# A change to a kernel

A Trainium2 kernel in raw Bass. Each change is traced through the code before it is run; then its result is given, and at the end why.

## The inputs

From the reference program:

~~~python
D_MODEL = 2048
BATCH = 1
SEQ = 512
DEPTH = 1
A_HEADS = 8
A_HEAD_DIM = 64
A_V_DIM = 2 * A_HEAD_DIM
A_WIDTH = A_HEADS * A_V_DIM
B_HEADS = 8
B_Q_LORA = 512
B_KV_LORA = 512
B_NOPE = 128
B_ROPE = 64
B_V_DIM = 128
B_WIDTH = B_HEADS * B_V_DIM
N_BRANCH = 2
ROPE_THETA = 10000.0
NORM_EPS = 1e-6
SUBLN_EPS = 1e-5
Q_BLOCK = 128
A_Q_COLS = A_HEADS * 2 * A_HEAD_DIM
A_K_COLS = A_HEADS * 2 * A_HEAD_DIM
A_V_COLS = A_WIDTH
A_G_COLS = A_WIDTH
B_CQ_COLS = B_Q_LORA
B_CKV_COLS = B_KV_LORA
B_KR_COLS = B_ROPE
B_G_COLS = B_WIDTH
MERGE_COLS = N_BRANCH * D_MODEL
_SIZES = [A_Q_COLS, A_K_COLS, A_V_COLS, A_G_COLS, B_CQ_COLS, B_CKV_COLS, B_KR_COLS, B_G_COLS, MERGE_COLS]
IN_COLS = sum(_SIZES)
SPLIT_POINTS = [int(v) for v in np.cumsum(_SIZES)[:-1]]
kernel_name = "hybrid_diffattn_mla_gated_encoder"
_drawn_inputs = setup_inputs
def setup_inputs(seed: int = 0) -> dict:
    key = jax.random.key(seed)
    ks = jax.random.split(key, 20)
    f32 = jnp.float32
    nrm = lambda k, shape, fan_in: jax.random.normal(k, shape, f32) * (fan_in ** -0.5)
    gain = lambda k, shape: 1.0 + 0.02 * jax.random.normal(k, shape, f32)
    x = jax.random.normal(ks[0], (BATCH, SEQ, D_MODEL), f32)
    offsets = jax.random.randint(ks[1], (BATCH, 1), 0, 1024, dtype=jnp.int32)
    positions = (jnp.arange(SEQ, dtype=jnp.int32)[None, :] + offsets).astype(jnp.int32)
    return {
        "x": x,
        "positions": positions,
        "norm_g": gain(ks[2], (DEPTH, D_MODEL)),
        "w_in": nrm(ks[3], (DEPTH, D_MODEL, IN_COLS), D_MODEL),
        "lam_q1": 0.1 * jax.random.normal(ks[4], (DEPTH, A_HEAD_DIM), f32),
        "lam_k1": 0.1 * jax.random.normal(ks[5], (DEPTH, A_HEAD_DIM), f32),
        "lam_q2": 0.1 * jax.random.normal(ks[6], (DEPTH, A_HEAD_DIM), f32),
        "lam_k2": 0.1 * jax.random.normal(ks[7], (DEPTH, A_HEAD_DIM), f32),
        "a_subln_g": gain(ks[8], (DEPTH, A_V_DIM)),
        "w_oa": nrm(ks[9], (DEPTH, A_WIDTH, D_MODEL), A_WIDTH),
        "q_norm_g": gain(ks[10], (DEPTH, B_Q_LORA)),
        "w_uq": nrm(ks[11], (DEPTH, B_Q_LORA, B_HEADS * (B_NOPE + B_ROPE)), B_Q_LORA),
        "kv_norm_g": gain(ks[12], (DEPTH, B_KV_LORA)),
        "w_ukv": nrm(ks[13], (DEPTH, B_KV_LORA, B_HEADS * (B_NOPE + B_V_DIM)), B_KV_LORA),
        "w_ob": nrm(ks[14], (DEPTH, B_WIDTH, D_MODEL), B_WIDTH),
        "w_out": nrm(ks[15], (DEPTH, D_MODEL, D_MODEL), D_MODEL),
        "final_g": gain(ks[16], (D_MODEL,)),
    }
def setup_inputs(seed=0):
    import zlib
    import numpy as np
    out = dict(_drawn_inputs(seed))
    spreads = {}
    factors = {'norm_g': 5.261,
     'lam_k1': 6.959,
     'lam_q2': 7.335,
     'lam_k2': 2.81,
     'a_subln_g': 8.0,
     'q_norm_g': 8.0,
     'kv_norm_g': 8.0,
     'final_g': 2.904}
    for name, (base, spread) in spreads.items():
        noise = np.random.default_rng([zlib.crc32(name.encode()), seed]).standard_normal(out[name].shape)
        drawn = base * np.exp(spread * noise) if base else spread * noise
        out[name] = __import__('jax').numpy.asarray(drawn.astype(out[name].dtype))
    for name, factor in factors.items():
        out[name] = (out[name] * factor).astype(out[name].dtype)
    return out
~~~

## The kernel

This version passes the check below. Parts that the changes do not touch are left out, as marked.

~~~python
import math
from collections import namedtuple
from contextlib import ExitStack
import concourse.bass as bass
from concourse import mybir
F32 = mybir.dt.float32
F32R = mybir.dt.float32r
I32 = mybir.dt.int32
ALU = mybir.AluOpType
ACT = mybir.ActivationFunctionType
AX_X = mybir.AxisListType.X
P = 128
SEQ, D_MODEL = 512, 2048
TOK = SEQ // P
KT = D_MODEL // P
# ... lines 16 to 18 left out
LT = LORA // P
AQ, AK, AV, AG = 0, 1024, 2048, 3072
CQ, CKV, KR, BG, MG = 4096, 4608, 5120, 5184, 6208
A_SCALE = A_DIM ** -0.5
# ... lines 23 to 26 left out
SLOTS = 4
# ... lines 28 to 48 left out
HALF_T, HALF_K = SEQ // 2, KT // 2
M_GROUPS, GROUP = 5, 1024
OUT_G = M_GROUPS
M_RAW, M_HI = 6, 3
# ... lines 53 to 67 left out
def merge_steps():
# ... lines 69 to 73 left out
    n_merge = len(steps) - sum(len(ks) for _, _, ks in OUT_PASSES)
    turn = [0] * M_RAW
    free = [0] * OWN_RAW + [HALF_K + V_SPLIT] * (M_RAW - OWN_RAW)
    for st in steps:
# ... lines 78 to 83 left out
        st.raw = min(slots, key=lambda slot: free[slot])
        turn[st.raw] += 1
        st.landed, st.free_at = 32 * turn[st.raw], free[st.raw]
        free[st.raw] = st.n + 1
# ... lines 88 to 91 left out
MERGE, N_MERGE = merge_steps()
OUT0, N_ALL = N_MERGE, len(MERGE)
# ... lines 94 to 96 left out
def end_of(kind, g):
    return max(st.n for st in MERGE if st.kind == kind and st.g == g) + 1
FIRST_END = [end_of("X", g) for g in range(M_GROUPS + 1)]
SECOND_END = [end_of("Y", g) for g in range(M_GROUPS + 1)]
SHARED_END = max(st.n for st in MERGE[:N_MERGE] if st.raw >= OWN_RAW) + 1
# ... lines 102 to 105 left out
UNIT_PAIR = [0, 1, 2, 3, 4, 5, 6, 7, 4, 5, 6, 7, 0, 1, 2, 3]
UNIT_BANK = [2, 3, 4, 5, 6, 7, 4, 5, 6, 7, 4, 5, 6, 7, 4, 5]
EARLY_UNITS = 6
TURN_X_AT = {0: (6,), 1: (7,), 2: (8, 9, 10, 11), 3: (12, 13, 14, 15)}
RAW_AT, SUMS_AT, S12_LO_AT, S34_LO_AT = 4, 5, 6, 7
S12_HI_AT, S34_HI_AT, STORE_A21_AT = 5, 6, 4
C_SQUARE_AT, C_SCALE_AT, C_VAR_AT = (8, 9, 12, 13), (11, 12, 15, 16), (10, 14)
TURN_2_STEP = 2
TWO_PI_1 = 6.28125
# ... lines 115 to 123 stand in the diff
PI_DOWN = 3.1415925
FINAL_STORES = [(1, "last", slice(3 * SEQ, 4 * SEQ)), (2, "start", slice(0, MID))]
X_PARTS = [(0, slice(0, D_MODEL // 2)), (0, slice(D_MODEL // 2, D_MODEL)), (1, slice(0, D_MODEL // 2)),
           (1, slice(D_MODEL // 2, D_MODEL)), (2, slice(0, D_MODEL)), (3, slice(0, D_MODEL))]
X_SPLIT = 2
X_HOME = [2, 3, 0, 1]
HALF_PIECE = SEQ
# ... lines 131 to 147 left out
def hybrid_encoder(nc, x, positions, norm_g, w_in, lam_q1, lam_k1, lam_q2, lam_k2, a_subln_g, w_oa,
                   q_norm_g, w_uq, kv_norm_g, w_ukv, w_ob, w_out, final_g, consts, out):
    ctx = ExitStack()
    with ctx:
# ... lines 152 to 157 left out
        h_hi = at("h_hi", 0, [P, KT, SEQ], F32R)
        h_lo = at("h_lo", 32, [P, KT, SEQ], F32R)
        h_raw = at("h_raw", 32, [P, KT, SEQ])
        spare = at("spare", 0, [P, KT, SEQ])
        h_raw1 = at("h_raw1", 144, [P, KT, HALF_T])
# ... lines 163 to 165 left out
        s12_raw = at("s12_raw", 96, [P, HALF_K, 2, HALF_T])
        s12_lo = at("s12_lo", 96, [P, HALF_K, 2, HALF_T], F32R)
        s12_hi = at("s12_hi", 112, [P, HALF_K, 2, HALF_T], F32R)
# ... lines 169 to 194 left out
        part = at("part", 192, [P, TOK, SEQ])
# ... lines 196 to 255 left out
        g_in = small[:, 0:KT]
# ... lines 257 to 275 left out
        duo = [ctx.enter_context(nc.psum_tensor(f"duo{i}", [P, 2 * SEQ], F32)) for i in range(4)]
        bank = [duo[i // 2][:, (i % 2) * SEQ:(i % 2 + 1) * SEQ] for i in range(8)]
# ... lines 278 to 292 left out
        landed = [sem(f"landed{i}") for i in range(SLOTS)]
# ... lines 294 to 307 left out
        x_turned, h_hi_ready, h_lo_ready, h_raw_ready = (
            sem("x_turned"), sem("h_hi_ready"), sem("h_lo_ready"), sem("h_raw_ready"))
# ... lines 310 to 313 left out
        m_lo_first = sem("m_lo_first")
# ... lines 315 to 317 left out
        m_in = [sem(f"m_in{i}") for i in range(M_RAW)]
        m_first, m_sum = sem("m_first"), sem("m_sum")
        m_hi_ready, m_lo_ready, m_used = sem("m_hi_ready"), sem("m_lo_ready"), sem("m_used")
# ... lines 321 to 374 left out
        def raw_of(st, p0, p1):
            if st.n >= OUT0:
                return blocks(o_raw, o_spare, o_spare2, st, p0, p1)
            return blocks(m_raw, spare, h_raw, st, p0, p1)
# ... lines 379 to 382 left out
        def hi_of(st, p0, p1):
            own = o_hi[st.hi] if st.n >= OUT0 else m_hi[:, st.hi, :]
            return own[:, p0 * SEQ:p1 * SEQ].rearrange("p (a b) -> p a b", b=HALF_T)
# ... lines 386 to 394 left out
        def _(sp):
            def load(piece, parts):
# ... lines 397 to 399 left out
                for dst, src in parts:
                    sp.dma_start(dst, src).then_inc(landed[piece.slot], 16)
            def rows(w, r0, n, col, width):
                return w[0, r0 * P:(r0 + n) * P, bass.ds(col, width)].rearrange("(k p) c -> p k c", p=P)
            def block_piece(piece, w, r0, col):
                raw = w_raw[:, piece.slot, :].rearrange("p (k c) -> p k c", k=8)
# ... lines 406 to 421 left out
            def up_pieces(h, odd):
                piece = Piece(B0, h, B_STEPS)
                width = B_NOPE + B_ROPE
                if odd:
                    raw = w_raw[:, piece.slot, 0:HALF_PIECE].rearrange("p (k c) -> p k c", k=LT)
                    load(piece, [(raw[:, 2 * j:2 * j + 2, :], rows(w_uq, 2 * j, 2, h * width, B_NOPE))
                                 for j in range(2)])
                else:
                    raw = w_raw[:, piece.slot, :].rearrange("p (k c) -> p k c", k=LT)
# ... lines 431 to 433 left out
                raw = w_raw[:, piece.slot, 0:HALF_PIECE].rearrange("p (k c) -> p k c", k=LT)
                load(piece, [(raw[:, 2 * j:2 * j + 2, :], rows(w_ukv, 2 * j, 2, h * (2 * P), P))
                             for j in range(2)])
            def value_piece(g, half):
                piece = Piece(C0 + VB_STEP + 2 * g + half)
                raw = w_raw[:, piece.slot, :].rearrange("p (k h c) -> p k h c", k=2, h=4)
# ... lines 440 to 454 left out
            def merge_piece(n):
# ... lines 456 to 458 left out
                if st.kind in ("C", "L"):
# ... lines 460 to 462 left out
                    for dst, src in parts:
                        sp.dma_start(dst, src).then_inc(m_in[st.raw], 16)
# ... lines 465 to 477 left out
                for dst, src in parts:
                    sp.dma_start(dst, src).then_inc(m_in[st.raw], 16)
            def y_piece(i):
# ... lines 481 to 483 left out
                raw = w_raw[:, piece.slot, :].rearrange("p (k c) -> p k c", k=2)
# ... lines 485 to 511 left out
            for i, (t, cols) in enumerate(X_PARTS):
                if i == X_SPLIT + 2:
                    merge_piece(0)
                    with nc.allow_non_contiguous_dma("gains by partition"):
                        sp.dma_start(g_in, norm_g[0, :].rearrange("(t p) -> p t", p=P)).then_inc(g_in_in, 16)
# ... lines 517 to 527 left out
            sp.dma_start(h_raw[:, 0:HALF_K, HALF_T:SEQ], a21_d.rearrange("p (k c) -> p k c", c=HALF_T)).then_inc(a21_moved, 16)
# ... lines 529 to 548 left out
            for s in range(2):
                piece = Piece(C0 + KR_STEP + s)
                raw = w_raw[:, piece.slot, :].rearrange("p (k c) -> p k c", k=8)
# ... lines 552 to 627 left out
        def _(act):
            def split_hi(piece, cols=2 * HALF_PIECE):
                act.wait_ge(landed[piece.slot], (piece.turn + 1) * 32)
                act.activation(w_hi[:, piece.slot, 0:cols], w_raw[:, piece.slot, 0:cols], ACT.Copy
                               ).then_inc(hi_ready, 1)
            def proj_split_hi(dst, src, piece_end, n_use, use_sem):
# ... lines 634 to 636 left out
                act.activation(dst, src, ACT.Copy).then_inc(proj_hi, 1)
            def pt_hi_a(head, t):
                act.wait_ge(p_turned, tile_no(head, t))
                act.activation(pt_hi_whole[:, :, t * P:(t + 1) * P],
                               TR[:, :].rearrange("p (k c) -> p k c", k=TOK), ACT.Copy).then_inc(pt_hi_ready, 1)
            def pt_hi(head, t, src):
# ... lines 643 to 645 left out
                act.activation(pt[:, 0, :, (t % 2) * P:(t % 2 + 1) * P],
                               src[:, :].rearrange("p (k c) -> p k c", k=TOK), ACT.Copy).then_inc(pt_hi_ready, 1)
            def exp_a(head, t):
                act.wait_ge(bias_ready, tile_no(head, t))
                for m in range(2):
                    b = 2 * (t % 2) + m
                    last = act.activation(e[:, t % 2, m, :], e[:, t % 2, m, :], ACT.Exp, bias=nm[:, b:b + 1],
                                          scale=A_SCALE, accum_out=sums[:, b:b + 1])
# ... lines 654 to 665 left out
            def v_hi_a(head):
# ... lines 667 to 669 left out
                act.activation(v_hl[:, 0, :, :], v_raw[:, :, :], ACT.Copy).then_inc(v_hi_ready, 1)
            def v_hi_b(H):
                act.wait_ge(v_in, H * 16 + 16)
                act.wait_ge(pv_done, H * 2 - HEADS)
                act.activation(v_hl[:, 0, :, :], vb_raw[:, :, :], ACT.Copy).then_inc(v_hi_ready, 1)
            def keep_vb(j):
# ... lines 676 to 686 left out
                act.activation(vb_keep[:, t, :], SC[2 + j % 2][:, :], ACT.Copy).then_inc(v_kept, 1)
                act.wait_ge(v_kept, TOK + j + 1)
                act.dma_start(v_d[t * P:(t + 1) * P, g * SEQ:(g + 1) * SEQ], vb_keep[:, t, :]).then_inc(v_out[t % 2], 16)
            def c_hi_of(i):
                act.wait_ge(c_turned, i + 1)
                act.activation(c_hi[:, i, :], bank[C_TURN_BANK[i]][:, :], ACT.Copy,
                               scale=(g_kv, g_q)[i // LT][:, i % LT:i % LT + 1]).then_inc(c_hi_ready, 1)
            def rope_tables():
# ... lines 695 to 698 left out
                act.activation(cos_t[:, :], eg[:, :], ACT.Sin, scale=-1.0, bias=half_pi).then_inc(trig_ready, 1)
# ... lines 700 to 709 left out
            def merge_hi(n):
                st = MERGE[n]
                if st.kind in ("X", "Y"):
                    act.wait_ge(m_sum, st.sums)
                else:
                    act.wait_ge(m_in[st.raw], st.landed)
                if n == OUT0:
                    act.wait_ge(y_read, TOK * 7)
                elif n == OUT0 + 1:
                    act.wait_ge(used, Y_END - 2)
                elif n == OUT0 + 2:
                    act.wait_ge(used, Y_END)
                elif n == N_ALL - 1:
                    act.wait_ge(m_used, MID_END)
# ... lines 724 to 729 stand in the diff
                if n >= M_HI:
                    act.wait_ge(m_used, n - (M_HI - 1))
                act.activation(hi_of(st, 2 * half, 2 * half + 2), raw_of(st, 2 * half, 2 * half + 2), ACT.Copy
                               ).then_inc(m_hi_ready, 1)
            def unit_hi(i):
                act.wait_ge(x_turned, i + 1)
                half = slice(0, HALF_T) if i < 8 else slice(HALF_T, SEQ)
                for j in range(2):
                    k = 2 * UNIT_PAIR[i] + j
                    last = act.activation(h_hi[:, k, half], bank[UNIT_BANK[i]][:, j * HALF_T:(j + 1) * HALF_T], ACT.Copy,
                                          scale=g_in[:, k:k + 1])
                last.then_inc(h_hi_ready, 1)
            def late_hi(j, place=h_place):
# ... lines 743 to 750 left out
                act.activation(place.hi[:, ks, HALF_T:SEQ], whole[:, ks, HALF_T:SEQ], ACT.Copy).then_inc(late_hi_ready, 1)
            def s12_hi_of(j, place=h_place):
                act.wait_ge(s2_ready, 2 * place.turn + j + 1)
                ks = slice(4 * j, 4 * j + 4)
                act.activation(place.s12_hi[:, ks, :, :], place.s12_raw[:, ks, :, :], ACT.Copy).then_inc(s12_hi_ready, 1)
            def s34_hi_of(j, place=h_place):
# ... lines 757 to 761 left out
                act.activation(place.s34_hi[:, ks, :, :], place.s34_raw[:, ks, :, :], ACT.Copy).then_inc(s34_hi_ready, 1)
            def store_a21(place=h_place):
# ... lines 764 to 766 left out
                act.dma_start(a21_d.rearrange("p (k c) -> p k c", c=HALF_T), place.a21[:, :, :]).then_inc(a21_moved, 16)
            c_rows = (post_p1, post_u2, post_w, post_x)
            def keep_c(half):
# ... lines 770 to 776 left out
                for t in (2 * half, 2 * half + 1):
                    act.activation(c_rows[t][:, :], duo[t][:, :], ACT.Copy).then_inc(v_kept, 1)
# ... lines 779 to 786 left out
            def scale_c(t):
                act.wait_ge(c_rstd_ready, t // 2 + 1)
                act.wait_ge(c_squared, 2 * t + 2)
                for j in range(2):
                    part = c_rows[t][:, j * SEQ:(j + 1) * SEQ]
                    act.activation(part, part, ACT.Copy, scale=c_rstd[:, 2 * t + j:2 * t + j + 1]).then_inc(c_scaled, 1)
                act.wait_ge(c_scaled, 2 * t + 2)
                act.dma_start(c_d[t * P:(t + 1) * P, :], c_rows[t][:, :]).then_inc(v_out[t // 2], 16)
            def keep_p1(g):
# ... lines 796 to 800 left out
                act.activation(post_p1[:, :], duo[0][:, :], ACT.Copy).then_inc(p1_ready, 1)
# ... lines 802 to 808 left out
            def keep_start(t):
# ... lines 810 to 815 left out
                act.activation(o_keep[:, t % 2, :], bank[t][:, :], ACT.Copy).then_inc(v_kept, 1)
                act.wait_ge(v_kept, TOK + VB_COPIES + t + 1)
                act.dma_start(start_d[t * P:(t + 1) * P, :], o_keep[:, t % 2, :]).then_inc(start_out[t % 2], 16)
            def keep_p2(g):
# ... lines 820 to 824 left out
                act.activation(post_z[:, :], duo[0][:, :], ACT.Copy).then_inc(p2_ready, 1)
            def block_out(buf, g, low, right, done):
                cols = group_cols(g, right) if g else slice(right * SEQ, (right + 1) * SEQ)
                act.dma_start((sig_d if g else v_d)[low * HALF_T:(low + 1) * HALF_T, cols].rearrange(
# ... lines 829 to 848 left out
                act.wait_ge(c22_ready, g + 1)
                act.wait_ge(c12_ready, g + 1)
                if g:
                    act.activation(post_x[:, :], post_x[:, :], ACT.Sigmoid).then_inc(g22_ready, 1)
                    act.wait_ge(g22_ready, g)
                block_out(post_x, g, 1, 1, g22_out)
            act.wait_ge(ones_set, 5)
# ... lines 856 to 868 stand in the diff
            square_x(4)
            unit_hi(6)
            square_x(5)
            unit_hi(7)
            half_hi(3, 0)
            half_hi(3, 1)
            for i in range(8, 12):
                unit_hi(i)
            merge_hi(4)
            for i in range(12, 16):
                unit_hi(i)
            merge_hi(5)
            act.wait_ge(gains_in, 16 * 3)
            def merge_step(n):
                if n + 1 in FIRST_END:
                    keep_p1(MERGE[n].g)
                if n + AHEAD < N_MERGE:
                    merge_hi(n + AHEAD)
                if n + 1 in SECOND_END:
                    keep_p2(MERGE[n].g)
# ... lines 889 to 920 left out
            def squares(h):
# ... lines 922 to 926 left out
                act.activation(vT_hi[:, :], vT[:, :], ACT.Copy).then_inc(o_square_hi, 1)
            def logarithm(h):
                act.wait_ge(o_summed, h)
                act.activation(vT[:, :], TR[:, :], ACT.Ln, bias=eps_t, scale=1.0 / P).then_inc(o_log_ready, 1)
            def root(h):
                act.wait_ge(o_log_ready, h)
                act.activation(vT[:, :], vT[:, :], ACT.Exp, scale=-0.5).then_inc(o_rstd_ready, 1)
# ... lines 934 to 998 left out
            def rope_his(i):
                act.wait_ge(rope_done, i + 1)
                if i == 0:
                    act.activation(kr_hi[:, :], rope_in[:, :], ACT.Copy).then_inc(rope_hi, 1)
            for s in range(C_STEPS):
# ... lines 1004 to 1008 left out
                for q in (2 * s, 2 * s + 1):
# ... lines 1010 to 1018 left out
                    if q == 2 * VB_STEP:
                        act.wait_ge(used, C0 + KR_STEP + 2)
                        act.activation(rope_sw[LOW, :], ACC[1][HIGH, :], ACT.Copy).then_inc(kr_moved, 1)
# ... lines 1022 to 1028 left out
            def b_step(s, h, pair, cur, prev):
# ... lines 1030 to 1043 left out
                if s == 1 and cur:
# ... lines 1045 to 1051 left out
                    act.activation(k_hl[:, 0, :], b_banks(pair)[1][:, :], ACT.Copy).then_inc(proj_hi, 1)
                if s == 2 and cur:
# ... lines 1054 to 1056 left out
                    act.activation(qr_hl[pair[1], :], rope_in[pair[1], :], ACT.Copy).then_inc(rope_hi, 1)
# ... lines 1058 to 1079 left out
            def quarter_hi(i):
# ... lines 1081 to 1084 left out
                act.activation(ga_hi[:, heads, toks], gated[:, :].rearrange("p (h c) -> p h c", h=2 * HEADS)[:, heads, toks],
                               ACT.Copy).then_inc(ga_hi_ready, 1)
# ... lines 1087 to 1093 left out
            def merged_hi(kt):
                act.wait_ge(m_turned, kt + 1)
                act.activation(mg_hi[:, kt, :], turn_bank(kt)[:, :], ACT.Copy).then_inc(mg_hi_ready, 1)
# ... lines 1097 to 1125 left out
            def scale_a(t):
                act.wait_ge(f_rstd_ready, t + 1)
                act.activation(mid[:, t, :], mid[:, t, :], ACT.Copy, scale=f_rstd[:, t:t + 1]).then_inc(scaled_a, 1)
# ... lines 1129 to 1164 left out
        def _(dve):
# ... lines 1166 to 1170 left out
            def split_lo(piece, cols=2 * HALF_PIECE):
                dve.wait_ge(hi_ready, piece.after(0))
                dve.tensor_tensor(w_lo[:, piece.slot, 0:cols], w_raw[:, piece.slot, 0:cols],
                                  w_hi[:, piece.slot, 0:cols].bitcast(F32), ALU.subtract).then_inc(lo_ready, 1)
# ... lines 1175 to 1178 left out
            def pt_lo_a(head, t):
                dve.wait_ge(pt_hi_ready, tile_no(head, t))
                c = slice(t * P, (t + 1) * P)
                dve.tensor_tensor(pt_lo_whole[:, :, c], TR[:, :].rearrange("p (k c) -> p k c", k=TOK),
                                  pt_hi_whole[:, :, c].bitcast(F32), ALU.subtract).then_inc(pt_lo_ready, 1)
            def pt_lo(head, t, src):
                dve.wait_ge(pt_hi_ready, tile_no(head, t))
                c = slice((t % 2) * P, (t % 2 + 1) * P)
                dve.tensor_tensor(pt[:, 1, :, c], src[:, :].rearrange("p (k c) -> p k c", k=TOK),
                                  pt[:, 0, :, c].bitcast(F32), ALU.subtract).then_inc(pt_lo_ready, 1)
            def max_a(head, t, first):
# ... lines 1190 to 1196 left out
                for m in range(2):
                    b = 2 * (t % 2) + m
                    last = dve.tensor_tensor_reduce(out=e[:, t % 2, m, :], in0=SC[b][:, :], in1=dist[:, t, :],
                                                    scale=1.0, scalar=-3.0e38, op0=ALU.add, op1=ALU.max,
# ... lines 1201 to 1204 left out
                dve.tensor_scalar(nm[:, b:b + 2], mx[:, b:b + 2], -A_SCALE, None, ALU.mult).then_inc(bias_ready, 1)
            def norm_a(head, t):
# ... lines 1207 to 1217 left out
                dve.scalar_tensor_tensor(e[:, t % 2, 0, :], e[:, t % 2, 0, :], rs[:, b:b + 1], e[:, t % 2, 1, :],
                                         ALU.mult, ALU.subtract).then_inc(p_ready, 1)
            def max_b(head, t):
# ... lines 1221 to 1224 left out
                dve.tensor_scalar(nm[:, t:t + 1], mx[:, t:t + 1], -B_SCALE, None, ALU.mult).then_inc(bias_ready, 1)
# ... lines 1226 to 1234 left out
            def gate_mult(head, src):
                dve.wait_ge(gate_sig, head + 1)
                dve.tensor_tensor(gate_of(head), src[:, :], eg[:, :], ALU.mult).then_inc(acc_read, 1)
# ... lines 1238 to 1250 left out
            def round_angles(r, n1, n0):
# ... lines 1252 to 1254 left out
                link(dve.tensor_tensor(n0[:, :], n0[:, :], n1[:, :], ALU.subtract))
            def norm_x(t, cols):
                dve.tensor_scalar(x_tok_in[:, X_HOME[t], cols], x_tok_in[:, X_HOME[t], cols], x_rstd[:, t:t + 1], None, ALU.mult
                                  ).then_inc(x_normed, 1)
            def norm_tile(t):
                if t < X_SPLIT:
                    dve.wait_ge(x_ss_ready, 2 * t + 1)
                    link(dve.tensor_scalar(x_half_var[:, t:t + 1], x_half_ss[:, t:t + 1], 1.0 / D_MODEL, NORM_EPS,
                                           ALU.mult, ALU.add))
                    dve.wait_ge(x_ss_ready, 2 * t + 2)
                    dve.scalar_tensor_tensor(x_var[:, t:t + 1], x_ss[:, t:t + 1], 1.0 / D_MODEL, x_half_var[:, t:t + 1],
                                             ALU.mult, ALU.add).then_inc(x_var_ready, 1)
                else:
                    dve.wait_ge(x_ss_ready, X_SPLIT + t + 1)
                    dve.tensor_scalar(x_var[:, t:t + 1], x_ss[:, t:t + 1], 1.0 / D_MODEL, NORM_EPS, ALU.mult, ALU.add
# ... lines 1270 to 1276 left out
            def part_lo(st, p0, p1, done):
                dve.tensor_tensor(lo_of(st, p0, p1), raw_of(st, p0, p1), hi_of(st, p0, p1).bitcast(F32),
                                  ALU.subtract).then_inc(done, 1)
            def merge_lo(n):
                st = MERGE[n]
                dve.wait_ge(m_hi_ready, his_by(n))
                part_lo(st, 0, st.parts, m_lo_ready)
            firsts = [0]
            def merge_sums(n):
                st = MERGE[n]
                if st.kind not in ("X", "Y"):
                    return
                p = [raw_of(st, i, i + 1) for i in range(4)]
                def first(dst, a, b):
                    firsts[0] += 1
                    dve.tensor_tensor(dst, a, b, ALU.subtract).then_inc(m_first, 1)
                dve.wait_ge(m_in[st.raw], st.landed)
                if st.kind == "X":
                    first(p[1], p[1], p[0])
                    dve.wait_ge(m_first, firsts[0])
                    dve.tensor_tensor(p[2], p[2], p[1], ALU.subtract).then_inc(m_sum, 1)
                else:
                    first(p[1], p[3], p[1])
# ... lines 1300 to 1307 stand in the diff
                    last = dve.scalar_tensor_tensor(h_lo[:, k, half], bank[UNIT_BANK[i]][:, j * HALF_T:(j + 1) * HALF_T],
                                                    g_in[:, k:k + 1], h_hi[:, k, half].bitcast(F32),
                                                    ALU.mult, ALU.subtract)
                last.then_inc(h_lo_ready, 1)
            def late_lo(j, place=h_place):
                whole = o_spare2 if place.turn else h_raw
                ks = slice(4 * j, 4 * j + 4)
                dve.wait_ge(late_hi_ready, 2 * place.turn + j + 1)
                dve.tensor_tensor(place.lo[:, ks, HALF_T:SEQ], whole[:, ks, HALF_T:SEQ],
                                  place.hi[:, ks, HALF_T:SEQ].bitcast(F32), ALU.subtract).then_inc(late_lo_ready, 1)
            def whole_of(j, place=h_place):
                if place.turn:
                    dve.wait_ge(mg_lo_ready, 12 + 4 * j)
                    dve.wait_ge(merged_ready, 4 * TOK)
# ... lines 1322 to 1328 stand in the diff
                                     (place.a22[:, ks, :], low, slice(HALF_T, SEQ)),
                                     (place.s34_raw[:, ks, 0, :], ks, slice(0, HALF_T)),
                                     (place.s34_raw[:, ks, 1, :], low, slice(0, HALF_T))):
                    dve.tensor_tensor(dst, place.hi[:, k, toks].bitcast(F32), place.lo[:, k, toks].bitcast(F32), ALU.add
                                      ).then_inc(h_raw_ready, 1)
            def sums_of(j, place=h_place):
                ks = slice(4 * j, 4 * j + 4)
# ... lines 1336 to 1341 left out
                dve.tensor_tensor(s2, s1, a11, ALU.subtract).then_inc(s2_ready, 1)
                dve.wait_ge(s2_ready, done)
                dve.tensor_tensor(a12, a12, s2, ALU.subtract).then_inc(s4_ready, 1)
                dve.tensor_tensor(a11, a11, a21, ALU.subtract).then_inc(s3_ready, 1)
            def s12_lo_of(j, place=h_place):
# ... lines 1347 to 1349 left out
                dve.tensor_tensor(place.s12_lo[:, ks, :, :], place.s12_raw[:, ks, :, :], place.s12_hi[:, ks, :, :].bitcast(F32),
                                  ALU.subtract).then_inc(s12_lo_ready, 1)
            def s34_lo_of(j, place=h_place):
                dve.wait_ge(s34_hi_ready, 2 * place.turn + j + 1)
                ks = slice(4 * j, 4 * j + 4)
                dve.tensor_tensor(place.s34_lo[:, ks, :, :], place.s34_raw[:, ks, :, :], place.s34_hi[:, ks, :, :].bitcast(F32),
                                  ALU.subtract).then_inc(s34_lo_ready, 1)
# ... lines 1357 to 1383 left out
            def sum_c21(g):
                dve.wait_ge(m_used, SECOND_END[g])
                dve.wait_ge(c22_ready, g + 1)
                dve.tensor_tensor(post_u2[:, :], post_u2[:, :], duo[3][:, :], ALU.subtract).then_inc(c21_ready, 1)
# ... lines 1388 to 1390 left out
            def c_variance(i):
                dve.wait_ge(c_squared, 4 * (i + 1))
                dve.tensor_scalar(c_var[:, 4 * i:4 * i + 4], c_ss[:, 4 * i:4 * i + 4], 1.0 / LORA, NORM_EPS, ALU.mult, ALU.add
# ... lines 1394 to 1413 left out
            def out_c21_c11():
                dve.wait_ge(m_used, MID_END)
                dve.wait_ge(c22_ready, OUT_G + 1)
                dve.tensor_tensor(o_u2[:, :, :], o_u2[:, :, :], od, ALU.subtract).then_inc(c21_ready, 1)
                dve.wait_ge(a_full, 2 * OUT_G + 2)
                dve.tensor_tensor(o_p1[:, :, :], o_p1[:, :, :], oa, ALU.add).then_inc(c11_ready, 1)
# ... lines 1420 to 1434 stand in the diff
            norm_tile(2)
            unit_lo(6)
            norm_tile(3)
            unit_lo(7)
            dve.wait_ge(m_hi_ready, his_by(3) - 1)
            part_lo(MERGE[3], 0, 2, m_lo_first)
            dve.wait_ge(m_hi_ready, his_by(3))
            part_lo(MERGE[3], 2, 4, m_lo_ready)
            for i in range(8, 12):
                unit_lo(i)
            merge_lo(4)
            for i in range(12, 16):
                unit_lo(i)
            def merge_step(n):
                ends = n + 1 in SECOND_END
                if n + 1 < N_MERGE and n in LOW_FIRST:
                    merge_lo(n + 1)
                if n + AHEAD < N_MERGE and not ends:
                    merge_sums(n + AHEAD)
                if n + 1 < N_MERGE and n not in LOW_FIRST:
                    merge_lo(n + 1)
# ... lines 1456 to 1513 left out
            def a_step(s, head, cur, prev, first=False):
# ... lines 1515 to 1568 left out
                if s == 5 and prev:
                    dve.wait_ge(o_normed, h)
                    dve.wait_ge(acc_read, h * A_READS)
                    dve.tensor_tensor(gate_of(h - 1), gate_of(h - 1), oT[:, :], ALU.mult).then_inc(head_gated, 1)
# ... lines 1573 to 1588 left out
            def c_lo_of(i):
# ... lines 1590 to 1593 left out
                dve.scalar_tensor_tensor(c_lo[:, i, :], bank[C_TURN_BANK[i]][:, :], (g_kv, g_q)[i // LT][:, i % LT:i % LT + 1],
                                         c_hi[:, i, :].bitcast(F32), ALU.mult, ALU.subtract).then_inc(c_lo_ready, 1)
            def rotate(i, src, read=None):
# ... lines 1597 to 1599 left out
                dve.tensor_tensor(rope_in[:, :], src[:, :], cos_t[:, :], ALU.mult).then_inc(read or rope_cos, 1)
                dve.tensor_tensor(rope_sw[:, :], rope_sw[:, :], sin_t[:, :], ALU.mult).then_inc(rope_sin, 1)
# ... lines 1602 to 1605 left out
            def kr_split_lo(piece):
# ... lines 1607 to 1609 left out
                dve.tensor_tensor(of_tiles, raw_tiles, of_tiles.bitcast(F32), ALU.subtract).then_inc(lo_ready, 1)
# ... lines 1611 to 1640 left out
            def b_step(s, h, pair, cur, prev):
# ... lines 1642 to 1667 left out
                if s == 2 and prev:
                    dve.wait_ge(pv_done, H * 2 - HEADS)
                    dve.wait_ge(acc_read, h * B_READS + (B_READ0 - 2))
                    dve.tensor_tensor(gate_of(H - 1), OB[:, :], gate_of(H - 1), ALU.mult).then_inc(head_gated, 1)
# ... lines 1672 to 1692 left out
            def quarter_lo(i):
                dve.wait_ge(ga_hi_ready, i + 1)
                heads, toks = slice(4 * (i % 2), 4 * (i % 2) + 4), slice((i // 2) * HALF_T, (i // 2 + 1) * HALF_T)
                dve.tensor_tensor(ga_lo[:, heads, toks], gated[:, :].rearrange("p (h c) -> p h c", h=2 * HEADS)[:, heads, toks],
                                  ga_hi[:, heads, toks].bitcast(F32), ALU.subtract).then_inc(ga_lo_ready, 1)
# ... lines 1698 to 1700 left out
            def gated_lo(head):
                dve.wait_ge(g_hi_ready, GATED_ORDER.index(head) + 1)
                dve.tensor_tensor(gb_hl[:, head - HEADS, 1, :], gated[:, head * SEQ:(head + 1) * SEQ],
                                  gb_hl[:, head - HEADS, 0, :].bitcast(F32), ALU.subtract).then_inc(g_lo_ready, 1)
            def gate_y(u, t):
# ... lines 1706 to 1717 left out
                dve.tensor_tensor(dst, y_bank(u, t)[:, :], sig[:, u % 2, t, :], ALU.mult).then_inc(y_read, 1)
# ... lines 1719 to 1729 left out
            def merged_lo(kt):
                dve.wait_ge(mg_hi_ready, kt + 1)
                dve.tensor_tensor(mg_lo[:, kt, :], turn_bank(kt)[:, :], mg_hi[:, kt, :].bitcast(F32),
                                  ALU.subtract).then_inc(mg_lo_ready, 1)
# ... lines 1734 to 1803 left out
            for t in range(TOK):
                dve.wait_ge(f_squared, t + 1)
                dve.tensor_tensor(start[:, t, :], start[:, t, :], fg[:, 0:MID], ALU.mult).then_inc(gained, 1)
            for t in range(TOK):
                dve.wait_ge(f_squared, TOK + t + 1)
                dve.tensor_tensor(mid[:, t, :], mid[:, t, :], fg[:, MID:3 * SEQ], ALU.mult).then_inc(gained, 1)
            dve.tensor_tensor(f_sum[:, :], f_ss[:, 0:TOK], f_ss[:, TOK:2 * TOK], ALU.add).then_inc(f_sum_ready, 1)
            dve.wait_ge(f_sum_ready, 1)
            dve.tensor_scalar(f_sum[:, :], f_sum[:, :], 1.0 / D_MODEL, NORM_EPS, ALU.mult, ALU.add).then_inc(f_sum_ready, 1)
            dve.wait_ge(f_sum_ready, 2)
            def add_x(t):
                dve.wait_ge(chunk_done, (TOK - 1) + t + 1)
                dve.wait_ge(last_in, 16)
                dve.tensor_tensor(last_x[:, t, :], bank[L_BANK[t]][:, :], last_x[:, t, :], ALU.add).then_inc(x_added, 1)
            def variance(t):
                dve.wait_ge(f_squared, 2 * TOK + t + 1)
                dve.scalar_tensor_tensor(f_var[:, t:t + 1], f_ss[:, 2 * TOK + t:2 * TOK + t + 1], 1.0 / D_MODEL,
                                         f_sum[:, t:t + 1], ALU.mult, ALU.add).then_inc(f_var_ready, 1)
            def scale_v(t):
                dve.wait_ge(gained, TOK)
                dve.wait_ge(f_rstd_ready, t + 1)
                dve.scalar_tensor_tensor(last_x[:, t, :], last_x[:, t, :], f_rstd[:, t:t + 1], fg[:, 3 * SEQ:D_MODEL],
                                         ALU.mult, ALU.mult).then_inc(scaled_v, 1)
                dve.tensor_scalar(start[:, t, :], start[:, t, :], f_rstd[:, t:t + 1], None, ALU.mult).then_inc(scaled_v, 1)
# ... lines 1828 to 1832 left out
        def _(pe):
# ... lines 1834 to 1909 left out
            pe.wait_ge(cst_in, 16)
            pe.wait_ge(ones_set, 5)
            def turn_unit(i, t):
                for j in range(2):
                    k = 2 * UNIT_PAIR[i] + j
                    c = j * HALF_T + (t % 2) * P
# ... lines 1916 to 1922 stand in the diff
                turn_unit(i, half)
                turn_unit(i, half + 1).then_inc(x_turned, 1)
            for _ in range(WARM_UP):
                pe.matmul(bank[0][:, 0:P], ident, ident, start=True, stop=True)
            pe.wait_ge(x_normed, 1)
            for i in range(EARLY_UNITS):
                turn_unit(i, 0)
            for _ in range(WARM_UP_TURN):
                pe.matmul(bank[0][:, 0:P], ident, ident, start=True, stop=True)
            for i in range(EARLY_UNITS):
                pe.wait_ge(x_normed, 2 if i < HALF_K // 2 else 3)
                turn_unit(i, 1).then_inc(x_turned, 1)
            def block_of(place, which, k, j):
# ... lines 1936 to 1940 left out
                k0, t0 = {"A11": (0, 0), "A12": (HALF_K, 0), "A22": (HALF_K, HALF_T)}[which]
                c = slice(t0 + j * P, t0 + (j + 1) * P)
                return place.hi[:, k0 + k, c], place.lo[:, k0 + k, c]
            def product(st, duo_no, which, part_no):
                place = place_of(st.g)
                dst = place.duos["ABCD".index(duo_no)]
                w_high, w_low = hi_of(st, part_no, part_no + 1), lo_of(st, part_no, part_no + 1)
# ... lines 1948 to 1951 left out
            def start_columns(st):
# ... lines 1953 to 1956 left out
                for t in range(TOK):
# ... lines 1958 to 1960 left out
                    for j in range(4):
                        kt = 4 * st.k + j
                        last = three(bank[t][:, :], mg_hi[:, kt, q], mg_lo[:, kt, q], hi_of(st, j, j + 1),
                                     lo_of(st, j, j + 1), kt == 0, kt == KT - 1)
                    if st.final and t < TOK - 1:
                        last.then_inc(chunk_done, 1)
                return last
# ... lines 1968 to 1992 stand in the diff
                return last
            def merge_product(n):
                st = MERGE[n]
                g, k = st.g, st.k
                if n not in HALVED:
                    pe.wait_ge(m_lo_ready, n + 1)
# ... lines 1999 to 2319 left out
            for t in range(TOK):
# ... lines 2321 to 2326 left out
                for n in range(MID_END, N_ALL):
                    st = MERGE[n]
                    if t == 0:
                        pe.wait_ge(m_lo_ready, n + 1)
# ... lines 2331 to 2358 left out
~~~

## The check

Each version is built for the chip and then run in the instruction-level simulator with its race detector on. The run must end, and the outputs must be finite and agree with the reference within bounds. A version can fail by a data race, a semaphore race, a deadlock, NaN or inf, wrong values, a read of memory that it has not written, or a refusal by the build. The simulator fills memory that was never written with NaN and refuses most reads of bytes that still belong to an earlier tile. The race detector takes semaphore waits and drains, with what follows from them, as order. Queue order serves between TensorE's matmuls and transposes, except in the row-tile case below; on another engine it does not order a compute instruction's write after an earlier compute instruction's read, whatever the distance. It also counts as data races, when nothing orders them, two engines on one PSUM bank and 32-partition quadrant, reads included; two matmuls from different row tiles of one tiling mode into one bank and quadrant; and two Pool instructions in which different Q7 cores both read or both write the same 16 partitions, the cores being counted from each operand's start partition. A wait on an engine's compute instruction covers its earlier compute instructions. Most reads of SBUF or PSUM bytes last written under another tensor's name are refused, padding included.

## Change 1, to the kernel above

~~~diff
--- before.py
+++ after.py
@@ -115,9 +115,10 @@
 TWO_PI_2 = 1.93500518798828125e-3
 TWO_PI_3 = 2 * math.pi - TWO_PI_1 - TWO_PI_2
 GATED_ORDER = [head for step in sorted(GATED_AT) for head in GATED_AT[step]]
-HALVED = (0, 3)
+HALVED = (0, 1, 3)
+SPLIT_HIS = (0, 0, 1, 3)
 def his_by(n):
-    return n + 1 + sum(s <= n for s in HALVED)
+    return n + 1 + sum(s <= n for s in SPLIT_HIS)
 WARM_UP, WARM_UP_TURN = 20, 2
 ROUND_1 = 1.5 * 2.0 ** 23
 ROUND_2048 = 1.5 * 2.0 ** 34
@@ -724,6 +725,15 @@
                 elif n >= M_HI:
                     act.wait_ge(m_used, n - (M_HI - 1))
                 act.activation(hi_of(st, 0, st.parts), raw_of(st, 0, st.parts), ACT.Copy).then_inc(m_hi_ready, 1)
+            def first_hi(part):
+                st = MERGE[0]
+                act.wait_ge(m_in[st.raw], st.landed)
+                act.activation(hi_of(st, part, part + 1), raw_of(st, part, part + 1), ACT.Copy).then_inc(m_hi_ready, 1)
+            def first_unit_hi(j):
+                act.wait_ge(x_turned, 1)
+                k = 2 * UNIT_PAIR[0] + j
+                act.activation(h_hi[:, k, 0:HALF_T], bank[UNIT_BANK[0]][:, j * HALF_T:(j + 1) * HALF_T], ACT.Copy,
+                               scale=g_in[:, k:k + 1]).then_inc(h_hi_ready, 1)
             def half_hi(n, half):
                 st = MERGE[n]
                 act.wait_ge(m_in[st.raw], st.landed)
@@ -856,13 +866,16 @@
             act.activation(f_sum[:, 0:1], ones, ACT.Square)
             for i in range(4):
                 square_x(i)
-            half_hi(0, 0)
             act.wait_ge(g_in_in, 16)
-            unit_hi(0)
+            first_hi(0)
+            first_unit_hi(0)
+            first_unit_hi(1)
+            first_hi(1)
+            unit_hi(1)
             half_hi(0, 1)
-            for i in range(1, 3):
-                unit_hi(i)
-            merge_hi(1)
+            unit_hi(2)
+            half_hi(1, 0)
+            half_hi(1, 1)
             for i in range(3, EARLY_UNITS):
                 unit_hi(i)
             merge_hi(2)
@@ -1300,8 +1313,14 @@
                     first(p[0], p[0], p[2])
                     dve.wait_ge(m_first, firsts[0])
                     dve.tensor_tensor(p[0], p[0], p[1], ALU.add).then_inc(m_sum, 1)
+            def first_unit_lo(j):
+                dve.wait_ge(h_hi_ready, 2)
+                k = 2 * UNIT_PAIR[0] + j
+                dve.scalar_tensor_tensor(h_lo[:, k, 0:HALF_T], bank[UNIT_BANK[0]][:, j * HALF_T:(j + 1) * HALF_T],
+                                         g_in[:, k:k + 1], h_hi[:, k, 0:HALF_T].bitcast(F32), ALU.mult, ALU.subtract
+                                         ).then_inc(h_lo_ready, 1)
             def unit_lo(i):
-                dve.wait_ge(h_hi_ready, i + 1)
+                dve.wait_ge(h_hi_ready, i + 2)
                 half = slice(0, HALF_T) if i < 8 else slice(HALF_T, SEQ)
                 for j in range(2):
                     k = 2 * UNIT_PAIR[i] + j
@@ -1322,7 +1341,7 @@
                     dve.wait_ge(y_read, 8 * TOK)
                     dve.wait_ge(used, Y_END)
                 else:
-                    dve.wait_ge(h_lo_ready, len(UNIT_PAIR))
+                    dve.wait_ge(h_lo_ready, len(UNIT_PAIR) + 1)
                 ks = slice(4 * j, 4 * j + 4)
                 low = slice(HALF_K + 4 * j, HALF_K + 4 * j + 4)
                 for dst, k, toks in ((place.a21[:, ks, :], ks, slice(HALF_T, SEQ)),
@@ -1420,15 +1439,19 @@
             norm_tile(0)
             norm_tile(1)
             dve.wait_ge(g_in_in, 16)
-            dve.wait_ge(m_hi_ready, 1)
-            part_lo(MERGE[0], 0, 1, m_lo_first)
-            unit_lo(0)
-            part_lo(MERGE[0], 1, 2, m_lo_first)
+            for j in range(2):
+                dve.wait_ge(m_hi_ready, j + 1)
+                part_lo(MERGE[0], j, j + 1, m_lo_first)
+                first_unit_lo(j)
             unit_lo(1)
-            dve.wait_ge(m_hi_ready, 2)
-            part_lo(MERGE[0], 2, 4, m_lo_ready)
+            dve.wait_ge(m_hi_ready, his_by(0))
+            part_lo(MERGE[0], 2, 3, m_lo_first)
+            part_lo(MERGE[0], 3, 4, m_lo_ready)
             unit_lo(2)
-            merge_lo(1)
+            dve.wait_ge(m_hi_ready, his_by(1) - 1)
+            part_lo(MERGE[1], 0, 2, m_lo_first)
+            dve.wait_ge(m_hi_ready, his_by(1))
+            part_lo(MERGE[1], 2, 4, m_lo_ready)
             for i in range(3, EARLY_UNITS):
                 unit_lo(i)
             merge_lo(2)
@@ -1916,7 +1939,7 @@
                     last = pe.transpose(bank[UNIT_BANK[i]][:, c:c + P], x_tok_in[:, X_HOME[t], k * P:(k + 1) * P], ident)
                 return last
             def turn_whole(i):
-                pe.wait_ge(h_lo_ready, i - 3)
+                pe.wait_ge(h_lo_ready, i - 2)
                 if i == 8:
                     pe.wait_ge(x_normed, TOK + 1)
                 half = 2 * (i >= 8)
@@ -1968,25 +1991,34 @@
             def values(st, half):
                 i = st.k
                 if half == 0:
-                    pe.wait_ge(h_lo_ready, i + 1)
+                    if st.n == 0:
+                        pe.wait_ge(h_lo_ready, 1)
+                    else:
+                        pe.wait_ge(h_lo_ready, i + 2)
                     first_k, last_k = 0, KT - 1
                 else:
                     if st.n == V_SPLIT:
-                        pe.wait_ge(h_lo_ready, len(UNIT_PAIR))
+                        pe.wait_ge(h_lo_ready, len(UNIT_PAIR) + 1)
                     first_k, last_k = 2 * V_SPLIT, 2 * V_SPLIT - 1
                 for j in range(2):
                     k = 2 * i + j
+                    if st.n == 1 and j == 0:
+                        pe.wait_ge(m_lo_first, 4)
                     if st.n == 3 and j == 0:
-                        pe.wait_ge(m_lo_first, 3)
-                    if st.n in HALVED and j:
+                        pe.wait_ge(m_lo_first, 5)
+                    if st.n in (1, 3) and j:
                         pe.wait_ge(m_lo_ready, st.n + 1)
                     for t in (2 * half, 2 * half + 1):
-                        if st.n == 0 and j == 0 and t == 1:
-                            pe.wait_ge(h_lo_ready, 2)
                         q = slice(t * P, (t + 1) * P)
                         for c in range(2):
                             if st.n == 0 and j == 0 and t == 0:
                                 pe.wait_ge(m_lo_first, c + 1)
+                            if st.n == 0 and j == 0 and t == 1:
+                                pe.wait_ge(h_lo_ready, c + 2)
+                            if st.n == 0 and j == 1 and t == 0 and c == 0:
+                                pe.wait_ge(m_lo_first, 3)
+                            if st.n == 0 and j == 1 and t == 0 and c == 1:
+                                pe.wait_ge(m_lo_ready, 1)
                             w_high, w_low = hi_of(st, 2 * j + c, 2 * j + c + 1), lo_of(st, 2 * j + c, 2 * j + c + 1)
                             last = three(bank[2 * t + c][:, :], h_hi[:, k, q], h_lo[:, k, q], w_high, w_low,
                                          k == first_k, k == last_k)
~~~

### Trace

**Step 1. Hunks in order.**
- Constants: `HALVED` gains 1; `SPLIT_HIS = (0, 0, 1, 3)` now drives `his_by`.
- ACT definitions: `first_hi(part)` and `first_unit_hi(j)`, touching `m_in`, `m_hi_ready`, `x_turned`, `h_hi_ready`, `h_hi`, PSUM bank 2.
- ACT start: step 0 in three hi pieces, unit 0 in two, step 1 in two.
- DVE: `first_unit_lo(j)`; the `unit_lo` wait becomes `i + 2`.
- `whole_of`: `h_lo_ready` to 17.
- DVE start: lo parts of steps 0 and 1 split over `m_lo_first` and `m_lo_ready`.
- PE `turn_whole`: wait `i - 2`.
- PE `values`: waits on `h_lo_ready`, `m_lo_first`, `m_lo_ready` rewritten.

**Step 2. `his_by` against the ACT increments.** `his_by` gives n=0: 1+2=3; n=1: 2+3=5; n=2: 6; n=3: 4+4=8; n=4: 9. ACT increments `m_hi_ready` in this order: `first_hi(0)` 1, `first_hi(1)` 2, `half_hi(0, 1)` 3, `half_hi(1, 0)` 4, `half_hi(1, 1)` 5, `merge_hi(2)` 6, `half_hi(3, 0)` 7, `half_hi(3, 1)` 8, `merge_hi(4)` 9. Each number agrees, and later steps carry a constant offset of 4 with one increment each. `his_by(3) - 1` is 7, the first half of step 3.

**Step 3. Are the operands of `first_hi` written and legal?** `act.wait_ge(m_in[st.raw], st.landed)` asks for 32 on the slot's first turn, the whole of step 0's load. `half_hi(n, half)` waits on the same expression. The write covers one part, 512 columns, seen as [2, 256] through `hi_of`; `raw_of(st, i, i + 1)` is already used one part at a time in `merge_sums`. Parts 0 and 1 come from `first_hi`, parts 2 and 3 from `half_hi(0, 1)`: `hi_of(st, 2 * half, 2 * half + 2)` with half=1. All four are written once. Steps 0 and 1 are below `M_HI` = 3, so no slot reuse is in play for them.

**Step 4. `h_hi_ready` and unit 0.** `first_unit_hi(0)` gives 1, `first_unit_hi(1)` 2, `unit_hi(1)` 3, and `unit_hi(i)` i+2 up to 17. `unit_hi(0)` is no longer called, so it does not count twice. `unit_lo(i)` waits for `i + 2`, exactly its unit. `act.wait_ge(x_turned, 1)` covers both token tiles of unit 0, since the increment sits on `turn_unit(i, 1)` and PE is ordered. `g_in` is read after `act.wait_ge(g_in_in, 16)`, which now precedes the first piece.

Could ACT and DVE meet on bank 2? Both halves of unit 0 lie in `bank[UNIT_BANK[0]]` = bank 2, so `first_unit_lo(0)` running beside `first_unit_hi(1)` would collide; the PSUM page of the Trainium skill counts reads against reads in one bank and quadrant. Its wait is `dve.wait_ge(h_hi_ready, 2)` for either j, so ACT has left bank 2 before DVE enters. `unit_hi(1)` then reads bank 3 while DVE is in bank 2. No collision.

**Step 5. `h_lo_ready`.** DVE order: `first_unit_lo(0)` 1, `first_unit_lo(1)` 2, `unit_lo(1)` 3, `unit_lo(2)` 4, `unit_lo(i)` i+2, last 17. `whole_of` waits for 16+1=17 and `V_SPLIT` for 17.

`turn_whole(i)` overwrites a bank that an earlier unit used. i=6: bank 4, unit 2, needs 4, has 6-2=4. i=8: bank 6, unit 4, needs 6, has 6. i=10: bank 4, unit 6, needs 8, has 8. i=15: bank 5, unit 11, needs 13, has 13. The ACT read of each unit is covered because `unit_lo` waited for its `h_hi_ready`.

**Step 6. PE step 0, by hand.** `values` writes `bank[2 * t + c]`: t=0 banks 0 and 1, t=1 banks 2 and 3, which held units 0 and 1.
- j=0, t=0: `pe.wait_ge(h_lo_ready, 1)` covers k=0 only, and only k=0 is read. `m_lo_first >= c + 1`: c=0 wants part 0 (count 1), c=1 part 1 (count 2).
- j=0, t=1, c=0: `h_lo_ready >= 2`. Bank 2 is overwritten with start set; `first_unit_lo(1)` was its last reader. It also covers k=1 for the coming j=1.
- j=0, t=1, c=1: `h_lo_ready >= 3`, after `unit_lo(1)`, the last reader of bank 3.
- j=1, t=0: part 2 after `m_lo_first >= 3`, part 3 after `m_lo_ready >= 1`.
- j=1, t=1: the same parts, already waited for.

Does bank 3 start too early for c=1? The wait is placed before `three`, so it does not.

**Step 7. `m_lo_first` and `m_lo_ready` totals.** DVE `m_lo_first`: step 0 parts 0, 1, 2 give 1, 2, 3; step 1 lower half gives 4; step 3 lower half gives 5. PE waits 4 for n=1 and 5 for n=3. `m_lo_ready`: step 0 part 3 gives 1, step 1 upper half 2, `merge_lo(2)` 3, step 3 upper half 4, so count n+1 is kept. All are DVE increments in queue order, so no other increment can stand in for the awaited one.

With 1 in `HALVED`, `merge_product` drops `pe.wait_ge(m_lo_ready, n + 1)` for n=1. Its replacements are `m_lo_first >= 4` at j=0, for parts 0 and 1, and `if st.n in (1, 3) and j` waiting for 2 at j=1. n=0 lost that j clause, replaced by the two c-level waits of step 6.

**Step 8. h tiles of later steps.** n=1 reads k=2, 3: waits 1+2=3, unit 1. n=5 waits 7, unit 5; n=7 waits 9, unit 7. All match. Half 1 of steps 1 and 3 would matter only if `V_SPLIT` were below 4; its line is left out, but it needs units 12 to 15, which `TURN_X_AT` issues under key 3.

**Step 9. Is there a cycle?** DVE waits in turn for m_hi 1, h_hi 2, m_hi 2, h_hi 3, m_hi 3, h_hi 4, m_hi 4, m_hi 5. ACT produces m_hi 1, h_hi 1, 2, m_hi 2, h_hi 3, m_hi 3, h_hi 4, m_hi 4, 5, in the same order, waiting only on loads, gains and `x_turned` 1 to 3, which PE issues before step 0 after the first x tiles are normalised. `half_hi(3, 0)` needs step 0 used, by then free to finish. `unit_hi(6)` needs `turn_whole(6)`, which needs unit 2's lo, earlier on DVE. No cycle closes.

**Step 10. What the page hides.** Any wait on `h_hi_ready`, `h_lo_ready` or `m_hi_ready` with a literal in left-out lines would have become one to two counts early. Every printed one is shifted, rewritten for the new pieces, or goes through `his_by`. `lo_of`'s slots are left out too, but step 3's lo still follows `half_hi(3, 0)`, as its m_hi wait shows.

**Step 11. Forecast.** No fault was found. The riskiest new access is PE writing bank 2 in step 0 while unit 0's evacuation is split; `pe.wait_ge(h_lo_ready, c + 2)` closes it, together with `dve.wait_ge(h_hi_ready, 2)`. The arithmetic is unchanged, so the values should agree. A pass is expected.

Verdict before the run: it passes the check (chance of passing: 91 in 100).

### Result

The version passed the check. It also gave the right result on a Trainium2 chip.

## Why change 1 passed

A near version failed with a data race:

~~~text
PsumBankConflict: PSUM bank conflict (core 0): DVE READ(duo1) and the earlier Activation READ(duo1) both use PSUM bank 2, partitions 0-31, and nothing orders them: the earlier instruction is Activation instruction #9 and engine DVE is only synchronized with Activation instructions through #7.
Prior Instruction I-1244 : ACT Activation wait:S[x_turned]>=1 out=[dt.float32r@h_hi_49_set+512:[[8192, 128], [1, 256]]] in=[dt.float32@duo1_set+256:[[1024, 128], [1, 256]], 0, dt.float32@small_143_set+1:[[160, 128], [1, 1]], 0] func=ActivationFunctionType.Copy  update:S[h_hi_ready]++1
[cut]
~~~

From that version to this one:

~~~diff
--- before.py
+++ after.py
@@ -868,7 +868,8 @@
                 square_x(i)
             act.wait_ge(g_in_in, 16)
-            for j in range(2):
-                first_hi(j)
-                first_unit_hi(j)
+            first_hi(0)
+            first_unit_hi(0)
+            first_unit_hi(1)
+            first_hi(1)
             unit_hi(1)
             half_hi(0, 1)
@@ -1314,5 +1315,5 @@
                     dve.tensor_tensor(p[0], p[0], p[1], ALU.add).then_inc(m_sum, 1)
             def first_unit_lo(j):
-                dve.wait_ge(h_hi_ready, j + 1)
+                dve.wait_ge(h_hi_ready, 2)
                 k = 2 * UNIT_PAIR[0] + j
                 dve.scalar_tensor_tensor(h_lo[:, k, 0:HALF_T], bank[UNIT_BANK[0]][:, j * HALF_T:(j + 1) * HALF_T],
~~~

The easiest place to break is unit 0, whose two ACT copies now carry an increment each while both column halves sit in one bank: `bank[UNIT_BANK[0]]` is bank 2. The copies from `first_unit_hi(0)` and `first_unit_hi(1)` take `h_hi_ready` to 1 and 2. `first_unit_lo(j)` waits `dve.wait_ge(h_hi_ready, 2)` for either j, so ACT has left the bank before DVE reads any of it.

The near version waited `j + 1`. At j=0 DVE was released by the first copy, while the second still had to read the bank's other columns. The message shows this: the ACT read starts at `duo1_set+256` with gain `small_143_set+1`, which is k=1, and DVE is synchronised only through #7, not #9. The DVE read is that of `first_unit_lo(0)`, since the j=1 call already waited for 2, and so for #9. The message as printed gives the ACT instruction in full, and the DVE one only by engine, tensor, bank and partitions.

The deciding rule comes from the message and the Trainium skill's PSUM page: two engines on one bank and quadrant conflict even when both only read, and disjoint columns do not help. In the kernel before the change, a single increment after both copies of `unit_hi(0)` gave that order.

The trace in hindsight. The forecast was right. Step 4 decided it: it asked whether ACT and DVE could meet on bank 2 and closed that with the wait for 2, which the near version lacked at j=0. Recounting his_by (3, 5, 6, 8, 9), the h_lo_ready ends (17) and the m_lo_first counts (3, 4, 5) agrees. Step 8 took st.k equal to n and guessed at V_SPLIT, both from left-out lines; step 10 left open literal waits on the shifted semaphores and the slots of lo_of. The pass settles those doubts for the simulator, and the separate chip run gave the right result.

To carry over. When one PSUM evacuation is split into pieces with an increment each, check that a second engine reading that bank waits for the last piece there, even if both only read and their columns are disjoint.
